# A change to a kernel

A Trainium2 kernel in Tile. Each change is traced through the code before it is run; then its result is given, and at the end why.

## The inputs

From the reference program:

~~~python
D_MODEL = 1024
BATCH = 1
SEQ = 512
DEPTH = 2
GRID_W = 64
CTX_LEN = 256
ROPE_THETA = 10000.0
EPS = 1e-6
Q_BLOCK = 128
MLA_HEADS = 4
MLA_Q_RANK = 256
MLA_KV_RANK = 128
MLA_NOPE = 64
MLA_ROPE = 32
MLA_V = 64
DIFF_HEADS = 4
DIFF_QK = 32
DIFF_V = 2 * DIFF_QK
GQA_HEADS = 8
GQA_KV_HEADS = 2
GQA_DIM = 64
GQA_GROUP = GQA_HEADS // GQA_KV_HEADS
MIX_WIDTH = MLA_HEADS * MLA_V + DIFF_HEADS * DIFF_V + GQA_HEADS * GQA_DIM
FFN_HIDDEN = -(-8 * D_MODEL // (3 * 256)) * 256
IN_SIZES = (
    MLA_Q_RANK,
    MLA_KV_RANK + MLA_ROPE,
    DIFF_HEADS * 2 * DIFF_QK,
    DIFF_HEADS * 2 * DIFF_QK,
    DIFF_HEADS * DIFF_V,
    GQA_HEADS * GQA_DIM,
    GQA_KV_HEADS * GQA_DIM,
    GQA_KV_HEADS * GQA_DIM,
)
IN_WIDTH = sum(IN_SIZES)
MLA_SCALE = 1.0 / math.sqrt(MLA_NOPE + MLA_ROPE)
DIFF_SCALE = 1.0 / math.sqrt(DIFF_QK)
GQA_SCALE = 1.0 / math.sqrt(GQA_DIM)
kernel_name = "hymba_style_mla_diff_gqa_dit_block"
_drawn_inputs = setup_inputs
def setup_inputs(seed: int = 0) -> dict:
    key = jax.random.key(seed)
    ks = iter(jax.random.split(key, 32))
    def nrm(shape, scale):
        return jax.random.normal(next(ks), shape, jnp.float32) * scale
    def gain(shape):
        return 1.0 + 0.05 * jax.random.normal(next(ks), shape, jnp.float32)
    D = D_MODEL
    return {
        "x": nrm((BATCH, SEQ, D), 1.0),
        "c": nrm((BATCH, D), 1.0),
        "ctx": nrm((BATCH, CTX_LEN, D), 1.0),
        "c_ctx": nrm((D,), 1.0),
        "w_ada": nrm((DEPTH, D, 6 * D), 0.5 * D ** -0.5),
        "b_ada": nrm((DEPTH, 6 * D), 0.01),
        "g_attn_pre": gain((DEPTH, D)),
        "g_attn_post": gain((DEPTH, D)),
        "w_in": nrm((DEPTH, D, IN_WIDTH), D ** -0.5),
        "g_mla_q": gain((DEPTH, MLA_Q_RANK)),
        "w_mla_qb": nrm((DEPTH, MLA_Q_RANK, MLA_HEADS * (MLA_NOPE + MLA_ROPE)), MLA_Q_RANK ** -0.5),
        "g_mla_kv": gain((DEPTH, MLA_KV_RANK)),
        "w_mla_kvb": nrm((DEPTH, MLA_KV_RANK, MLA_HEADS * (MLA_NOPE + MLA_V)), MLA_KV_RANK ** -0.5),
        "lambda_q1": nrm((DEPTH, DIFF_QK), 0.1),
        "lambda_k1": nrm((DEPTH, DIFF_QK), 0.1),
        "lambda_q2": nrm((DEPTH, DIFF_QK), 0.1),
        "lambda_k2": nrm((DEPTH, DIFF_QK), 0.1),
        "g_diff_sub": gain((DEPTH, DIFF_V)),
        "g_gqa_q": gain((DEPTH, GQA_DIM)),
        "g_gqa_k": gain((DEPTH, GQA_DIM)),
        "w_out": nrm((DEPTH, MIX_WIDTH, D), MIX_WIDTH ** -0.5),
        "g_ffn_pre": gain((DEPTH, D)),
        "g_ffn_post": gain((DEPTH, D)),
        "w_ffn_gate": nrm((DEPTH, D, FFN_HIDDEN), D ** -0.5),
        "w_ffn_up": nrm((DEPTH, D, FFN_HIDDEN), D ** -0.5),
        "w_ffn_down": nrm((DEPTH, FFN_HIDDEN, D), FFN_HIDDEN ** -0.5),
    }
def setup_inputs(seed=0):
    import zlib
    import numpy as np
    out = dict(_drawn_inputs(seed))
    spreads = {}
    factors = {'g_attn_pre': 3.248,
     'g_attn_post': 2.794,
     'g_mla_q': 8.0,
     'g_mla_kv': 7.177,
     'lambda_q1': 7.352,
     'lambda_k1': 8.0,
     'lambda_q2': 7.781,
     'lambda_k2': 6.442,
     'g_diff_sub': 3.172,
     'g_gqa_q': 8.0,
     'g_gqa_k': 8.0,
     'g_ffn_post': 2.901}
    for name, (base, spread) in spreads.items():
        noise = np.random.default_rng([zlib.crc32(name.encode()), seed]).standard_normal(out[name].shape)
        drawn = base * np.exp(spread * noise) if base else spread * noise
        out[name] = __import__('jax').numpy.asarray(drawn.astype(out[name].dtype))
    for name, factor in factors.items():
        out[name] = (out[name] * factor).astype(out[name].dtype)
    return out
~~~

## The kernel

This version passes the check below. Parts that the changes do not touch are left out, as marked.

~~~python
import math
from contextlib import ExitStack
import numpy as np
import concourse.bass as bass
import concourse.tile as tile
from concourse import mybir
from concourse._compat import with_exitstack
from concourse.masks import make_identity
F32 = mybir.dt.float32
F32R = mybir.dt.float32r
AF = mybir.ActivationFunctionType
ALU = mybir.AluOpType
AX = mybir.AxisListType
D = 1024
SEQ = 512
CTX = 256
DEPTH = 2
GRID_W = 64
EPS = 1e-6
FF = 2816
NH = FF // 128
NK = D // 128
NL = SEQ // 128
NT = NL + CTX // 128
T = SEQ + CTX
# ... lines 26 to 29 left out
C_DQ, C_DK, C_QM, N1W = 0, 256, 512, 896
C_GQ, C_GK, C_KN, N2W = 0, 512, 640, 896
Y_DIFF, Y_MLA, Y_GQA = 0, 512, 0
W_QA, W_KVA, W_DQ, W_DV, W_GQ, W_GK = 0, 256, 416, 928, 1184, 1696
def _body(nc, tc, es, I, out):
    def pool(name, bufs=1, **kw):
        return es.enter_context(tc.tile_pool(name=name, bufs=bufs, **kw))
    cst = pool("cst")
    stat = pool("stat", 10)
# ... lines 39 to 46 stand in the diff
    mm = nc.tensor.matmul
# ... lines 48 to 57 stand in the diff
    V.memset(mhalf, -0.5)
    sel = cst.tile([128, 2, 2], F32, name="sel")
    V.memset(sel, 0.0)
    V.memset(sel[:, 0, 0:1], 1.0)
    V.memset(sel[:, 1, 1:2], 1.0)
    ropeS = cst.tile([128, NL, 2, 16], F32, name="ropeS")
    ropeL = cst.tile([128, NL, 2, 32], F32, name="ropeL")
    sc = cst.tile([128, 2, NK], F32, name="sc")
    mod_d = [drp.tile([2, 6, D], F32, name=f"mod{l}") for l in range(DEPTH)]
    x_d = [drp.tile([T, D], F32, name=f"xd{i}") for i in range(3)]
    def x_src(stage, t):
        if stage == 0:
            return I["x"][0, t * 128:(t + 1) * 128, :] if t < NL else \
                I["ctx"][0, (t - NL) * 128:(t - NL + 1) * 128, :]
        return x_d[stage - 1][t * 128:(t + 1) * 128, :]
    def split_h(eng, out_h, src):
        if eng == "a":
            A.copy(out=out_h, in_=src)
        elif eng == "g":
            G.tensor_scalar(out=out_h, in0=src, scalar1=1.0, scalar2=0.0, op0=ALU.mult, op1=ALU.add)
        else:
            V.tensor_copy(out=out_h, in_=src)
    def split_l(out_l, src, h, eng="v"):
        e = V if eng == "v" else G
        e.tensor_tensor(out=out_l, in0=src, in1=h.bitcast(F32), op=ALU.subtract)
    def wunit(nk, n, parts, heng, leng="v", scale=None):
        st = ring.tile([128, 1024], F32, tag="st", name="st", bufs=2)
        stv = st[:, :nk * n].rearrange("p (k n) -> p k n", k=nk)
        for c0, c1, src in parts:
# ... lines 87 to 91 left out
        h = ring.tile([128, 1024], F32R, tag="wh", name="wh", bufs=4)
        lo = ring.tile([128, 1024], F32R, tag="wl", name="wl", bufs=4)
        split_h(heng, h[:, :nk * n], st[:, :nk * n])
        split_l(lo[:, :nk * n], st[:, :nk * n], h[:, :nk * n], leng)
        return (h[:, :nk * n].rearrange("p (k n) -> p k n", k=nk),
                lo[:, :nk * n].rearrange("p (k n) -> p k n", k=nk))
    def mm3(ps, a, b, start, stop):
        mm(ps, lhsT=a[0], rhs=b[0], start=start, stop=False)
        mm(ps, lhsT=a[0], rhs=b[1], start=False, stop=False)
        mm(ps, lhsT=a[1], rhs=b[0], start=False, stop=stop)
    def rms_inv(ss, n, width):
        v = stat.tile([128, 16], F32, tag="v", name="v")
        V.tensor_scalar(out=v[:, :n], in0=ss, scalar1=1.0 / width, scalar2=EPS, op0=ALU.mult, op1=ALU.add)
# ... lines 105 to 128 stand in the diff
        for s in range(nstr):
            mm(ps[:2, :], lhsT=sel[:, s, :], rhs=acc[s], start=(s == 0), stop=(s == nstr - 1))
        ada_post(l, v, c0, ps, rowt)
        yield
    def ada_post(l, v, c0, ps, rowt):
        g = {1: "g_attn_pre", 2: "g_attn_post", 4: "g_ffn_pre", 5: "g_ffn_post"}.get(v)
        for h in range(2):
            x0, x1 = c0 + h * 256, c0 + (h + 1) * 256
# ... lines 137 to 140 left out
            if g is not None:
                dma(out=gr, in_=I[g][l, x0:x1].partition_broadcast(2))
                if v in (1, 4):
                    V.scalar_tensor_tensor(out=row, in0=row, scalar=1.0, in1=gr, op0=ALU.add, op1=ALU.mult)
                else:
                    V.tensor_tensor(out=row, in0=row, in1=gr, op=ALU.mult)
            dma2(out=mod_d[l][:, v, x0:x1], in_=row)
    def load_mod(dst, l, s, v):
# ... lines 149 to 215 stand in the diff
        TQ = NQ * 128
        lam_init = 0.8 - 0.6 * math.exp(-0.3 * l)
        N1 = natp.tile([128, NT, N1W], F32, tag="nat", name="N1")
        N2 = natp.tile([128, NT, N2W], F32, tag="nat", name="N2")
        with ExitStack() as sa:
            att = sa.enter_context(tc.tile_pool(name=f"att{l}", bufs=1, reuse_waits="tile"))
            def a_qk(name, dt=F32R):
                return att.tile([128, T], dt, tag="qk", name=name, bufs=4)
            def a_P(name, dt=F32):
                return att.tile([128, T], dt, tag="P", name=name, bufs=5)
            def a_sm(name="sm"):
                return att.tile([128, 512], F32, tag="sm", name=name, bufs=2)
            def a_OT(name):
                return att.tile([128, T], F32, tag="OT", name=name, bufs=3)
            gd = att.tile([128, 64], F32, name="gd")
            ggq = att.tile([128, 64], F32, name="ggq")
            ggk = att.tile([128, 64], F32, name="ggk")
            gmq = att.tile([128, 2], F32, name="gmq")
            gmk = att.tile([128, 1], F32, name="gmk")
            lamt = a_OT("lamt")[:, :128].rearrange("p (i d) -> p i d", i=4)
            kpn = att.tile([128, NT, 32], F32, name="kpn")
# ... lines 237 to 254 left out
            Vg = att.tile([128, 6, 2, 2, 64], F32R, name="Vg")
            def rope(out4, src4, table, t, H, half, tmps):
                t1, t2 = (x[:, :H * 2 * half].rearrange("p (h a d) -> p h a d", h=H, a=2) for x in tmps)
                c = table[:, t, 0, :].unsqueeze(1).unsqueeze(1).to_broadcast([128, H, 2, half])
                s = table[:, t, 1, :].unsqueeze(1).to_broadcast([128, H, half])
                V.tensor_tensor(out=t1, in0=src4, in1=c, op=ALU.mult)
                V.tensor_tensor(out=t2[:, :, 0, :], in0=src4[:, :, 1, :], in1=s, op=ALU.mult)
                V.tensor_tensor(out=t2[:, :, 1, :], in0=src4[:, :, 0, :], in1=s, op=ALU.mult)
                G.tensor_tensor(out=out4[:, :, 0, :], in0=t1[:, :, 0, :], in1=t2[:, :, 0, :], op=ALU.subtract)
                G.tensor_tensor(out=out4[:, :, 1, :], in0=t1[:, :, 1, :], in1=t2[:, :, 1, :], op=ALU.add)
            def rot(ap, H):
                return ap.rearrange("p (h a d) -> p h a d", h=H, a=2)
            if l == 0:
                later = (x for v in (2, 3, 4) for c0 in (0, 512) for x in ada_mac(
# ... lines 269 to 425 stand in the diff
            LAT, CTXP = 0, 1
            def pieces(n):
                return [(0, n)] if n <= 4 else [(0, 3), (3, 6)]
            def prep(name, n, src, w, evac):
                items = []
                for a, b in pieces(n):
                    def f(a=a, b=b):
                        tr = ps_m(name)
                        for t in range(a, b):
                            nc.tensor.transpose(tr[:w, (t - a) * 128:(t - a + 1) * 128], src(t), ident)
                        evac(tr[:w, :(b - a) * 128], slice(a * 128, b * 128))
# ... lines 437 to 446 left out
                return ring.tile([128, 1024], F32R, tag="wh", name=name, bufs=4)
            def r_l(name):
                return ring.tile([128, 1024], F32R, tag="wl", name=name, bufs=4)
# ... lines 450 to 535 left out
                    def f(a=a, b=b):
                        tr = ps_m("trO")
                        for t in range(a, b):
                            nc.tensor.transpose(tr[:, (t - a) * 128:(t - a + 1) * 128], OT[:, t * 128:(t + 1) * 128],
                                                ident)
                        V.tensor_tensor(out=dst[:, a:b],
                                        in0=tr[:, :(b - a) * 128].rearrange("p (t j d) -> p t j d", t=b - a, j=2),
                                        in1=box["ri"][:, :, a:b].rearrange("p j t -> p t j").unsqueeze(3)
                                        .to_broadcast([128, b - a, 2, 64]), op=ALU.mult)
# ... lines 545 to 551 left out
                        ss = stat.tile([128, 16], F32, tag="ss", name="ss")
# ... lines 553 to 613 left out
                    ch, cl = (ring.tile([128, 1024], F32R, tag="st", name=x, bufs=2)[:, :512] for x in ("ch", "cl"))
# ... lines 615 to 690 left out
            while n < N or ready or due:
# ... lines 692 to 723 left out
                for _ in range(-(-len(side) // nl)):
                    side.pop(0)()
                if norms and not side:
                    norms.pop(0)()
                n += 1
# ... lines 729 to 754 stand in the diff
                for k in (2 * u, 2 * u + 1):
                    mm3(p, (yT[t][:, 0, k, :], yT[t][:, 1, k, :]), (w[0][:, k % 2, :], w[1][:, k % 2, :]),
                        k == 0, k == NK - 1)
            for u in range(4):
                w = w_o(u, 0)
                for t in range(NQ):
                    part(banks[t], t, u, w)
# ... lines 762 to 764 left out
            for t in range(NQ):
# ... lines 766 to 769 left out
                if t == 0:
                    gm, am, bm = md[:, 0], md[:, 1], md[:, 2]
                if t == NL:
                    gm, am, bm = md[:, 3], md[:, 4], md[:, 0]
                if t in (0, NL):
                    load_mod(gm, l, s, 2)
                    load_mod(am, l, s, 4)
                    load_mod(bm, l, s, 3)
# ... lines 778 to 783 stand in the diff
            fa = sf.enter_context(tc.tile_pool(name=f"fa{l}", bufs=8, reuse_waits="tile"))
            aT = []
            with ExitStack() as s1:
                f1 = s1.enter_context(tc.tile_pool(name=f"f1{l}", bufs=1, reuse_waits="tile"))
                def f1t(tag, bufs, w=512):
                    return lambda: f1.tile([128, w], F32, tag=tag, name=tag, bufs=bufs)
                later = iter(()) if last else (
# ... lines 791 to 793 left out
                for ch in range(NH // 2):
                    W = []
# ... lines 796 to 799 left out
                    for jj in range(2):
                        j = 2 * ch + jj
                        if j < 8:
                            a = fa.tile([128, T], F32, tag="a", name="a")
                        else:
                            q, r = divmod(j - 8, 7)
                            if r == 0:
# ... lines 807 to 813 stand in the diff
                        else:
                            groups = [[(0, 4)], [(4, 6)]] if j == 0 else [[(0, 4), (4, 6)]]
                        for grp in groups:
                            for gu in range(2):
                                for k in range(NK):
                                    wh, wl = W[gu][k // 4]
                                    w = [x[:, k % 4, jj * 128:(jj + 1) * 128] for x in (wh, wl)]
# ... lines 821 to 832 stand in the diff
                        next(later, None)
                        next(later, None)
                for _ in later:
                    pass
            with ExitStack() as s2:
                f2 = s2.enter_context(tc.tile_pool(name=f"f2{l}", bufs=1, reuse_waits="tile"))
                yh = f2.tile([128, NT, 512], F32, name="yh")
                md = [f2.tile([128, D], F32, name=f"md{i}") for i in range(3)]
                ss0 = stat.tile([128, 8], F32, tag="ss0", name="ss0", bufs=2)
                if not last:
                    hT = new_hT()
                half = NQ // 2
                for hf in range(2):
# ... lines 846 to 857 stand in the diff
                                                                              hf * 512:(hf + 1) * 512])], "a")
                            for kk in range(2):
                                k = 2 * u + kk
                                sps = []
                                for a in range(0, nb, half):
                                    sp = f2.tile([128, 2, T // 2], F32R, tag="sp", name="sp", bufs=4)
                                    w = half * 128
                                    src = aT[k][:, c0 + a * 128:c0 + a * 128 + w]
# ... lines 866 to 879 left out
                        for i, t in enumerate(ts_):
                            for x in ends:
                                prod(i, *x)
                            if hf == 0:
                                half0(acc[i], yh[:, t, :], ss0[:, t:t + 1])
                                continue
                            s = 0 if t < NL else 1
                            if t in (0, NL):
                                load_mod(md[0], l, s, 5)
                                if not last:
# ... lines 890 to 903 stand in the diff
        inv = (np.float32(10000.0) ** (-np.arange(quarter, dtype=np.float32) / np.float32(quarter))).astype(np.float32)
        t = np.arange(SEQ)
        row, col = (t // GRID_W).astype(np.float32), (t % GRID_W).astype(np.float32)
        ang = np.concatenate([row[:, None] * inv, col[:, None] * inv], axis=-1).astype(np.float32)
        cs = np.stack([np.cos(ang), np.sin(ang)], axis=1).astype(np.float32)
        return np.ascontiguousarray(cs.reshape(NL, 128, 2, rot // 2).transpose(1, 0, 2, 3))
# ... lines 910 to 934 left out
~~~

## The check

Each version is built for the chip and then run in the instruction-level simulator with its race detector on. The run must end, and the outputs must be finite and agree with the reference within bounds. A version can fail by a data race, a semaphore race, a deadlock, NaN or inf, wrong values, a read of memory that it has not written, or a refusal by the build. The simulator fills memory that was never written with NaN and refuses most reads of bytes that still belong to an earlier tile. Tile gives a tile its slot at its first write; tiles of one tag take their slots in the order in which the code first writes them, while other ready work may be reordered; a deadlock over slots is found when the kernel is built.

## Change 1, to the kernel above

~~~diff
--- before.py
+++ after.py
@@ -39,8 +39,6 @@
     ring = pool("ring")
     natp = pool("natp", 2)
     arp = pool("arp", 1)
-    psp = pool("psp", 2, space=bass.MemoryType.PSUM)
-    pmp = pool("pmp", 4, space=bass.MemoryType.PSUM)
     drp = pool("drp", 1, space=bass.MemoryType.DRAM)
     dma = nc.sync.dma_start
     dma2 = nc.gpsimd.dma_start
@@ -48,10 +46,17 @@
     V = nc.vector
     A = nc.scalar
     G = nc.gpsimd
+    psum = {}
+    def psum_scope(stack, name, singles, doubles=0):
+        e = stack.enter_context(tc.tile_pool(name=name, bufs=1, reuse_waits="tile", space=bass.MemoryType.PSUM))
+        psum["m"] = lambda n: e.tile([128, 512], F32, tag="m", name=n, bufs=singles)
+        psum["s"] = lambda n: e.tile([128, 1024], F32, tag="s", name=n, bufs=doubles)
     def ps_s(name):
-        return psp.tile([128, 1024], F32, tag="s", name=name)
+        return psum["s"](name)
     def ps_m(name):
-        return pmp.tile([128, 512], F32, tag="m", name=name)
+        return psum["m"](name)
+    gst = ExitStack()
+    psum_scope(gst, "psg0", 8)
     ident = cst.tile([128, 128], F32, name="ident")
     make_identity(nc, ident)
     mhalf = cst.tile([128, 16], F32, name="mhalf")
@@ -105,24 +110,21 @@
         r = stat.tile([128, 16], F32, tag="r", name="r")
         G.tensor_tensor(out=r[:, :n], in0=v[:, :n], in1=mhalf[:, :n], op=ALU.pow)
         return r
-    def ada_native(l, v, c0, rowt, stt):
-        ps = ps_m(f"ada{l}{v}")
-        for k in range(NK):
-            st = stt()
-            dma(out=st, in_=I["w_ada"][l, k * 128:(k + 1) * 128, v * D + c0:v * D + c0 + 512])
-            mm(ps[:2, :], lhsT=sc[:, :, k], rhs=st, start=(k == 0), stop=(k == NK - 1))
-        ada_post(l, v, c0, ps, rowt)
+    def w_ada(l, v, c0, k):
+        return I["w_ada"][l, k * 128:(k + 1) * 128, v * D + c0:v * D + c0 + 512]
+    def mac(acc, st, k):
+        for s, a in enumerate(acc):
+            c = sc[:, s, k:k + 1]
+            if k == 0:
+                V.tensor_scalar(out=a, in0=st, scalar1=c, scalar2=None, op0=ALU.mult)
+            else:
+                V.scalar_tensor_tensor(out=a, in0=st, scalar=c, in1=a, op0=ALU.mult, op1=ALU.add)
     def ada_mac(l, v, c0, nstr, rowt, stt, acct):
         acc = [acct() for _ in range(nstr)]
         for k in range(NK):
             st = stt()
-            dma(out=st, in_=I["w_ada"][l, k * 128:(k + 1) * 128, v * D + c0:v * D + c0 + 512])
-            for s in range(nstr):
-                c = sc[:, s, k:k + 1]
-                if k == 0:
-                    V.tensor_scalar(out=acc[s], in0=st, scalar1=c, scalar2=None, op0=ALU.mult)
-                else:
-                    V.scalar_tensor_tensor(out=acc[s], in0=st, scalar=c, in1=acc[s], op0=ALU.mult, op1=ALU.add)
+            dma(out=st, in_=w_ada(l, v, c0, k))
+            mac(acc, st, k)
             if k in (2, 5):
                 yield
         ps = ps_m("adr")
@@ -149,67 +151,108 @@
         dma(out=dst, in_=mod_d[l][s, v, :].partition_broadcast(128))
     def new_hT():
         return arp.tile([128, 2, NT, NK, 128], F32R, tag="ar", name="hT")
-    def make_hT(hT, t, xt, tmp, a_mod, b_mod):
+    def row_inv(parts, junk):
         ss = stat.tile([128, 16], F32, tag="ss", name="ss")
-        A.activation(out=tmp, in_=xt, func=AF.Square, accum_out=ss[:, 0:1])
-        r = rms_inv(ss[:, 0:1], 1, D)
-        V.scalar_tensor_tensor(out=tmp, in0=xt, scalar=r[:, 0:1], in1=a_mod, op0=ALU.mult, op1=ALU.mult)
-        V.tensor_tensor(out=tmp, in0=tmp, in1=b_mod, op=ALU.add)
-        tr = ps_s("trx")
-        for k in range(NK):
-            nc.tensor.transpose(tr[:, k * 128:(k + 1) * 128], tmp[:, k * 128:(k + 1) * 128], ident)
-        trv = tr.rearrange("p (k n) -> p k n", k=NK)
-        split_h("a", hT[:, 0, t], trv)
-        split_l(hT[:, 1, t], trv, hT[:, 0, t])
+        for i, x in enumerate(parts):
+            A.activation(out=junk[i], in_=x, func=AF.Square, scale=1.0 / 32, accum_out=ss[:, i:i + 1])
+        return mean_inv(ss[:, 0:1], ss[:, 1:2] if len(parts) > 1 else None)
+    def mean_inv(a, b=None):
+        v = stat.tile([128, 16], F32, tag="v", name="v")
+        if b is None:
+            V.tensor_scalar(out=v[:, 0:1], in0=a, scalar1=EPS, scalar2=None, op0=ALU.add)
+        else:
+            V.tensor_scalar(out=v[:, 0:1], in0=a, scalar1=b, scalar2=EPS, op0=ALU.add, op1=ALU.add)
+        r = stat.tile([128, 16], F32, tag="r", name="r")
+        G.tensor_tensor(out=r[:, 0:1], in0=v[:, 0:1], in1=mhalf[:, 0:1], op=ALU.pow)
+        return r
+    def make_hT(hT, t, xs, tmp, a_mod, b_mod, r=None):
+        halves = [slice(0, 512), slice(512, 1024)]
+        if r is None:
+            r = row_inv(xs, [tmp[:, c] for c in halves])
+        for x, c in zip(xs, halves):
+            V.scalar_tensor_tensor(out=tmp[:, c], in0=x, scalar=r[:, 0:1], in1=a_mod[:, c], op0=ALU.mult, op1=ALU.mult)
+            G.tensor_tensor(out=tmp[:, c], in0=tmp[:, c], in1=b_mod[:, c], op=ALU.add)
+        for i in range(2):
+            tr = ps_m("trx")
+            for k in range(4):
+                nc.tensor.transpose(tr[:, k * 128:(k + 1) * 128], tmp[:, (4 * i + k) * 128:(4 * i + k + 1) * 128], ident)
+            trv = tr.rearrange("p (k n) -> p k n", k=4)
+            ks = slice(4 * i, 4 * i + 4)
+            split_h("a", hT[:, 0, t, ks], trv)
+            split_l(hT[:, 1, t, ks], trv, hT[:, 0, t, ks])
     def half0(ps, yh0, ss):
         A.copy(out=yh0, in_=ps)
-        A.activation(out=ps, in_=ps, func=AF.Square, accum_out=ss)
-    def residual(t, ps, yh0, ss0, g_mod, stage, dst, xt, nx):
+        A.activation(out=ps, in_=ps, func=AF.Square, scale=1.0 / 32, accum_out=ss)
+    def residual(t, ps, yh0, ss0, g_mod, stage, dst, xt, nx, fast=False):
         dma(out=xt, in_=x_src(stage, t))
         ss = stat.tile([128, 16], F32, tag="ss", name="ss")
-        A.activation(out=nx[:, 512:1024], in_=ps, func=AF.Square, accum_out=ss[:, 0:1])
-        V.tensor_tensor(out=ss[:, 1:2], in0=ss[:, 0:1], in1=ss0, op=ALU.add)
-        r = rms_inv(ss[:, 1:2], 1, D)
-        V.scalar_tensor_tensor(out=nx[:, 512:1024], in0=ps, scalar=r[:, 0:1], in1=g_mod[:, 512:1024],
-                               op0=ALU.mult, op1=ALU.mult)
-        V.scalar_tensor_tensor(out=nx[:, 0:512], in0=yh0, scalar=r[:, 0:1], in1=g_mod[:, 0:512],
-                               op0=ALU.mult, op1=ALU.mult)
-        G.tensor_tensor(out=nx, in0=nx, in1=xt, op=ALU.add)
-        if dst is not None:
-            dma2(out=dst, in_=nx)
+        A.activation(out=nx[1], in_=ps, func=AF.Square, scale=1.0 / 32, accum_out=ss[:, 0:1])
+        r = mean_inv(ss[:, 0:1], ss0)
+        for i, y in ((1, ps), (0, yh0)):
+            c = slice(512 * i, 512 * (i + 1))
+            V.scalar_tensor_tensor(out=nx[i], in0=y, scalar=r[:, 0:1], in1=g_mod[:, c], op0=ALU.mult, op1=ALU.mult)
+            e = V if fast else G
+            e.tensor_tensor(out=nx[i], in0=nx[i], in1=xt[:, c], op=ALU.add)
+            if dst is not None:
+                dma2(out=dst[:, c], in_=nx[i])
     with ExitStack() as s0:
         e0 = s0.enter_context(tc.tile_pool(name="e0", bufs=1, reuse_waits="tile"))
+        ones = e0.tile([128, 128], F32, name="ones")
+        V.memset(ones, 1.0)
+        selr = e0.tile([2, 2, 128], F32, name="selr")
+        for i in range(2):
+            V.tensor_copy(out=selr[:, i, :], in_=ident[0:2, i:i + 1].to_broadcast([2, 128]))
         crow = e0.tile([16, 128], F32, name="crow")
         dma(out=crow[0:8], in_=I["c"][0].rearrange("(k p) -> k p", p=128))
         dma(out=crow[8:16], in_=I["c_ctx"].rearrange("(k p) -> k p", p=128))
         psc = ps_m("psc")
         nc.tensor.transpose(psc[:, 0:16], crow, ident[:16, :16])
         A.activation(out=sc.rearrange("p s k -> p (s k)"), in_=psc[:, 0:16], func=AF.Silu)
-        def rowt():
-            return e0.tile([128, 768], F32, tag="row", name="row", bufs=4)
-        def stt():
-            return e0.tile([128, 512], F32, tag="st0", name="st0", bufs=6)
-        mac = (x for c0 in (0, 512) for x in ada_mac(0, 1, c0, 2, rowt, stt, lambda: e0.tile(
-            [128, 512], F32, tag="acc0", name="acc0", bufs=2)))
+        def bc(name, src):
+            t = e0.tile([128, D], F32, name=name)
+            dma(out=t, in_=src.partition_broadcast(128))
+            return t
+        am, bm = ([e0.tile([128, D], F32, name=f"{n}{s}") for s in range(2)] for n in "ab")
+        xts, rinv = {}, {}
+        def load_x(t):
+            xts[t] = e0.tile([128, D], F32, tag="x", name="xt", bufs=3)
+            dma(out=xts[t], in_=x_src(0, t))
         for c0 in (0, 512):
-            next(mac)
-            ada_native(0, 0, c0, rowt, stt)
-            next(mac)
-            next(mac)
+            acc = [e0.tile([128, 512], F32, tag="acc0", name="acc0", bufs=3) for _ in range(2)]
+            ps = ps_m("ada")
+            for k in range(NK):
+                for v in (1, 0):
+                    st = e0.tile([128, 512], F32, tag="st0", name="st0", bufs=5)
+                    dma(out=st, in_=w_ada(0, v, c0, k))
+                    if v:
+                        mac(acc, st, k)
+                    else:
+                        mm(ps[:2, :], lhsT=sc[:, :, k], rhs=st, start=(k == 0), stop=(k == NK - 1))
+            if c0 == 0:
+                gb, b1, b0 = bc("gb", I["g_attn_pre"][0]), bc("b1", I["b_ada"][0, D:2 * D]), bc("b0", I["b_ada"][0, 0:D])
+                V.tensor_scalar(out=b1, in0=b1, scalar1=1.0, scalar2=None, op0=ALU.add)
+                load_x(0)
+            c = slice(c0, c0 + 512)
+            row = e0.tile([2, 512], F32, tag="row", name="row", bufs=2)
+            A.copy(out=row, in_=ps[:2, :])
+            for s in range(2):
+                pa = ps_m("adb")
+                mm(pa, lhsT=ones, rhs=acc[s], start=True, stop=True)
+                V.tensor_tensor(out=am[s][:, c], in0=pa, in1=b1[:, c], op=ALU.add)
+                G.tensor_tensor(out=am[s][:, c], in0=am[s][:, c], in1=gb[:, c], op=ALU.mult)
+                pb = ps_m("adb")
+                mm(pb, lhsT=selr[:, s, :], rhs=row, start=True, stop=True)
+                V.tensor_tensor(out=bm[s][:, c], in0=pb, in1=b0[:, c], op=ALU.add)
         dma(out=ropeS, in_=I["rope_s"])
         dma(out=ropeL, in_=I["rope_l"])
         hT = new_hT()
-        for s in range(2):
-            am = e0.tile([128, D], F32, name=f"am{s}", tag="am", bufs=2)
-            bm = e0.tile([128, D], F32, name=f"bm{s}", tag="bm", bufs=2)
-            for t in (range(NL) if s == 0 else range(NL, NT)):
-                xt = e0.tile([128, D], F32, tag="x", name="xt", bufs=3)
-                dma(out=xt, in_=x_src(0, t))
-                if t in (0, NL):
-                    load_mod(am, 0, s, 1)
-                    load_mod(bm, 0, s, 0)
-                tmp = e0.tile([128, D], F32, tag="xtmp", name="xtmp", bufs=2)
-                make_hT(hT, t, xt, tmp, am, bm)
+        for t in range(NT):
+            if t:
+                load_x(t)
+            tmp = e0.tile([128, D], F32, tag="xtmp", name="xtmp", bufs=2)
+            s = 0 if t < NL else 1
+            xs = [xts[t][:, 0:512], xts[t][:, 512:1024]]
+            make_hT(hT, t, xs, tmp, am[s], bm[s])
     for l in range(DEPTH):
         last = l == DEPTH - 1
         NQ = NL if last else NT
@@ -269,157 +312,157 @@
                     0, v, c0, 2, lambda: a_P("row"), lambda: a_qk("ast", F32)[:, :512], a_sm))
             else:
                 later = iter(())
-            def gemm_chunk(parts_of, n, toks, cols_of, evac, side=True, outer=False):
-                def step(ws, u, t, p, c0, c1):
-                    wh, wl = ws[u]
-                    for k in (2 * u, 2 * u + 1):
-                        mm3(p, (hT[:, 0, t, k, :], hT[:, 1, t, k, :]), (wh[:, k % 2, c0:c1], wl[:, k % 2, c0:c1]),
-                            k == 0, k == NK - 1)
-                def done(t, p):
-                    raw = a_OT("raw")[:, :n]
-                    A.copy(out=raw[:, :p.shape[1]], in_=p)
-                    evac(t, raw)
-                    if side:
-                        next(later, None)
-                def bank(i, t, box={}):
-                    c0, c1 = cols_of(t)
-                    if i >= 4:
-                        return ps_m("pin")[:, :c1 - c0], c0, c1
-                    if i % 2 == 0:
-                        box[0] = ps_s("pin")
-                    return box[0][:, i % 2 * 512:i % 2 * 512 + c1 - c0], c0, c1
-                ws = []
-                if outer:
-                    ws = [wunit(2, n, parts_of(u), "a", "g") for u in range(4)]
-                    for t in toks:
-                        c0, c1 = cols_of(t)
-                        p = ps_m("pin")[:, :c1 - c0]
-                        for u in range(4):
-                            step(ws, u, t, p, c0, c1)
-                        done(t, p)
-                    return
-                for u in range(4):
-                    ws.append(wunit(2, n, parts_of(u), "a", "g"))
-                    for i, t in enumerate(toks):
-                        if u == 0:
-                            if i == 0:
-                                banks = []
-                            banks.append(bank(i, t))
-                        step(ws, u, t, *banks[i])
-                        if u == 3:
-                            done(t, banks[i][0])
+            toks = list(range(NT))
             def w_cols(u, c0, c1):
                 return I["w_in"][l, u * 256:(u + 1) * 256, c0:c1]
-            toks = list(range(NT))
+            def rms_rope(x, H, g, t):
+                sq = a_P("rr")[:, 0:H * 64]
+                A.activation(out=sq, in_=x, func=AF.Square)
+                ss = stat.tile([128, 16], F32, tag="ss", name="ss")
+                hd = lambda y: y.rearrange("p (h d) -> p h d", h=H)
+                V.tensor_reduce(out=ss[:, :H], in_=hd(sq), axis=AX.X, op=ALU.add)
+                r = rms_inv(ss[:, :H], H, 64)
+                V.tensor_tensor(out=hd(x), in0=hd(x), in1=r[:, :H].unsqueeze(2).to_broadcast([128, H, 64]), op=ALU.mult)
+                G.tensor_tensor(out=hd(x), in0=hd(x), in1=g.unsqueeze(1).to_broadcast([128, H, 64]), op=ALU.mult)
+                if t < NL:
+                    rope(rot(x, H), rot(x, H), ropeL, t, H, 32, (a_P("rr1"), a_P("rr2")))
+            def evac_gq(t, p):
+                x = N2[:, t, C_GQ:C_GQ + 512]
+                A.copy(out=x, in_=p)
+                rms_rope(x, 8, ggq, t)
+            def evac_v(t, p):
+                pd = p[:, 0:256].rearrange("p (h d) -> p h d", h=4)
+                pg = p[:, 384:512].rearrange("p (h d) -> p h d", h=2)
+                vt, gt = Vd[t // 2][:, t % 2], Vg[:, t]
+                x = N2[:, t, C_GK:C_GK + 128]
+                A.copy(out=x, in_=p[:, 256:384])
+                split_h("a", vt[:, :, 0, :], pd)
+                split_h("a", gt[:, :, 0, :], pg)
+                split_l(vt[:, :, 1, :], pd, vt[:, :, 0, :])
+                split_l(gt[:, :, 1, :], pg, gt[:, :, 0, :])
+                rms_rope(x, 2, ggk, t)
             def evac_a(t, p):
                 ctx_k = last and t >= NL
-                o = 0 if not ctx_k else -160
-                junk = a_P("junk")
+                o = 0 if ctx_k else 160
+                x, y, z = N1[:, t, C_QM:C_QM + 256], N2[:, t, C_KN:C_KN + 128], kpn[:, t, :]
                 ss = stat.tile([128, 16], F32, tag="ss", name="ss")
                 v = stat.tile([128, 16], F32, tag="v", name="v")
                 r = stat.tile([128, 16], F32, tag="r", name="r")
-                A.activation(out=junk[:, 0:128], in_=p[:, 256 + o:384 + o], func=AF.Square, accum_out=ss[:, 1:2])
+                A.copy(out=y, in_=p[:, 0:128])
+                A.copy(out=z, in_=p[:, 128:160])
+                if not ctx_k:
+                    A.copy(out=x, in_=p[:, 160:416])
+                junk = a_P("junk")
+                A.activation(out=junk[:, 0:128], in_=y, func=AF.Square, accum_out=ss[:, 1:2])
                 V.tensor_scalar(out=v[:, 1:2], in0=ss[:, 1:2], scalar1=1.0 / 128, scalar2=EPS,
                                 op0=ALU.mult, op1=ALU.add)
-                lo = 1
                 if not ctx_k:
-                    A.activation(out=junk[:, 128:384], in_=p[:, 0:256], func=AF.Square, accum_out=ss[:, 0:1])
+                    A.activation(out=junk[:, 128:384], in_=x, func=AF.Square, accum_out=ss[:, 0:1])
                     V.tensor_scalar(out=v[:, 0:1], in0=ss[:, 0:1], scalar1=1.0 / 256, scalar2=EPS,
                                     op0=ALU.mult, op1=ALU.add)
-                    lo = 0
+                lo = 1 if ctx_k else 0
                 G.tensor_tensor(out=r[:, lo:2], in0=v[:, lo:2], in1=mhalf[:, lo:2], op=ALU.pow)
                 if not ctx_k:
-                    A.activation(out=N1[:, t, C_QM:C_QM + 256], in_=p[:, 0:256], func=AF.Copy, scale=r[:, 0:1])
-                V.tensor_scalar(out=N2[:, t, C_KN:C_KN + 128], in0=p[:, 256 + o:384 + o], scalar1=r[:, 1:2],
-                                scalar2=None, op0=ALU.mult)
-                pe = p[:, 384 + o:416 + o]
+                    V.tensor_scalar(out=x, in0=x, scalar1=r[:, 0:1], scalar2=None, op0=ALU.mult)
+                V.tensor_scalar(out=y, in0=y, scalar1=r[:, 1:2], scalar2=None, op0=ALU.mult)
                 if t < NL:
-                    rope(rot(kpn[:, t, :], 1), rot(pe, 1), ropeS, t, 1, 16,
-                         (junk[:, 384:416], junk[:, 416:448]))
-                else:
-                    V.tensor_copy(out=kpn[:, t, :], in_=pe)
-            gemm_chunk(lambda u: [(0, 416, w_cols(u, W_QA, W_QA + 416))], 416, toks,
-                       lambda t: (160, 416) if last and t >= NL else (0, 416), evac_a, side=False, outer=True)
-            wq = wunit(2, 384, [(0, 384, I["w_mla_qb"][l])], "a", "g", gmq)
-            wkv = wunit(1, 512, [(0, 512, I["w_mla_kvb"][l])], "a", "g", gmk)
-            def transposed(cols, nt, h_out, l_out, src, scale=None):
-                w = cols[1] - cols[0]
-                tr = ps_s("trq")
-                for t in range(nt):
-                    nc.tensor.transpose(tr[:w, t * 128:(t + 1) * 128], src[:, t, cols[0]:cols[1]], ident)
-                split_h("a", h_out[:w, :nt * 128], tr[:w, :nt * 128])
-                split_l(l_out[:w, :nt * 128], tr[:w, :nt * 128], h_out[:w, :nt * 128])
-            qaT = [(a_qk("qaTh"), a_qk("qaTl")) for _ in range(2)]
-            for k in range(2):
-                transposed((C_QM + k * 128, C_QM + (k + 1) * 128), NQ, qaT[k][0], qaT[k][1], N1)
-            ckT = (a_P("ckTh", F32R), a_P("ckTl", F32R))
-            transposed((C_KN, C_KN + 128), NT, ckT[0], ckT[1], N2)
-            for t in range(NQ):
-                p = ps_m("pqm")[:, :384]
+                    rope(rot(z, 1), rot(z, 1), ropeS, t, 1, 16, (junk[:, 384:416], junk[:, 416:448]))
+            def evac_dqk(t, p):
+                if last and t >= NL:
+                    A.copy(out=N1[:, t, C_DK:C_DK + 256], in_=p)
+                    return
+                x = N1[:, t, C_DQ:C_DQ + 512]
+                A.copy(out=x, in_=p)
+                if t < NL:
+                    rope(rot(x, 16), rot(x, 16), ropeS, t, 16, 16, (a_P("ropa"), a_P("ropb")))
+            def mla_proj(wq, wkv):
+                def transposed(src, c0, nt, hl):
+                    for a in range(0, nt, 3):
+                        b = min(a + 3, nt)
+                        tr = ps_m("trq")
+                        for t in range(a, b):
+                            nc.tensor.transpose(tr[:, (t - a) * 128:(t - a + 1) * 128], src[:, t, c0:c0 + 128], ident)
+                        c = slice(a * 128, b * 128)
+                        split_h("a", hl[0][:, c], tr[:, :(b - a) * 128])
+                        split_l(hl[1][:, c], tr[:, :(b - a) * 128], hl[0][:, c])
+                qaT = [(a_qk("qaTh"), a_qk("qaTl")) for _ in range(2)]
+                ckT = (a_P("ckTh", F32R), a_P("ckTl", F32R))
+                transposed(N2, C_KN, NT, ckT)
                 for k in range(2):
-                    mm3(p, [x[:, t * 128:(t + 1) * 128] for x in qaT[k]], [x[:, k, :] for x in wq], k == 0, k == 1)
-                pv = p.rearrange("p (h d) -> p h d", h=4)
-                qv = N1[:, t, C_QM:C_QM + 384].rearrange("p (h d) -> p h d", h=4)
-                if t < NL:
-                    A.copy(out=qv[:, :, 0:64], in_=pv[:, :, 0:64])
-                    tm = a_OT("ropt")
-                    rope(qv[:, :, 64:96].rearrange("p h (a d) -> p h a d", a=2),
-                         pv[:, :, 64:96].rearrange("p h (a d) -> p h a d", a=2), ropeS, t, 4, 16,
-                         (tm[:, 0:128], tm[:, 128:256]))
-                else:
-                    A.copy(out=qv, in_=pv)
-            for t in range(NT):
-                p = ps_m("pkv")
-                mm3(p, [x[:, t * 128:(t + 1) * 128] for x in ckT], [x[:, 0, :] for x in wkv], True, True)
-                pv = p.rearrange("p (h d) -> p h d", h=4)
-                A.copy(out=N2[:, t, C_KN:C_KN + 256].rearrange("p (h d) -> p h d", h=4), in_=pv[:, :, 0:64])
-                vt = Vm[t // 2][:, t % 2]
-                A.copy(out=vt[:, :, 0, :], in_=pv[:, :, 64:128])
-                split_l(vt[:, :, 1, :], pv[:, :, 64:128], vt[:, :, 0, :])
-            def evac_dqk(t, p):
-                if t < NL:
-                    tm1, tm2 = a_P("ropa"), a_P("ropb")
-                    rope(rot(N1[:, t, C_DQ:C_DQ + 512], 16), rot(p, 16), ropeS, t, 16, 16, (tm1, tm2))
-                elif last:
-                    V.tensor_copy(out=N1[:, t, C_DK:C_DK + 256], in_=p[:, :256])
-                else:
-                    V.tensor_copy(out=N1[:, t, C_DQ:C_DQ + 512], in_=p)
-            gemm_chunk(lambda u: [(0, 512, w_cols(u, W_DQ, W_DQ + 512))], 512, toks,
-                       lambda t: (256, 512) if last and t >= NL else (0, 512), evac_dqk)
-            def rms_rope(dst, p, H, g, t):
-                n = H * 64
-                tm = a_P("rr")
-                sq = tm[:, 0:n]
-                A.activation(out=sq, in_=p, func=AF.Square)
-                ss = stat.tile([128, 16], F32, tag="ss", name="ss")
-                hd = lambda x: x.rearrange("p (h d) -> p h d", h=H)
-                V.tensor_reduce(out=ss[:, :H], in_=hd(sq), axis=AX.X, op=ALU.add)
-                r = rms_inv(ss[:, :H], H, 64)
-                V.tensor_tensor(out=hd(sq), in0=hd(p), in1=r[:, :H].unsqueeze(2).to_broadcast([128, H, 64]),
-                                op=ALU.mult)
-                gb = g.unsqueeze(1).to_broadcast([128, H, 64])
-                if t < NL:
-                    G.tensor_tensor(out=hd(sq), in0=hd(sq), in1=gb, op=ALU.mult)
-                    rope(rot(dst, H), rot(sq, H), ropeL, t, H, 32, (a_P("rr1"), a_P("rr2")))
-                else:
-                    G.tensor_tensor(out=hd(dst), in0=hd(sq), in1=gb, op=ALU.mult)
-            def evac_v(t, p):
-                pd = p[:, 0:256].rearrange("p (h d) -> p h d", h=4)
-                vt = Vd[t // 2][:, t % 2]
-                split_h("v", vt[:, :, 0, :], pd)
-                split_l(vt[:, :, 1, :], pd, vt[:, :, 0, :], "g")
-                pg = p[:, 384:512].rearrange("p (h d) -> p h d", h=2)
-                split_h("v", Vg[:, t, :, 0, :], pg)
-                split_l(Vg[:, t, :, 1, :], pg, Vg[:, t, :, 0, :], "g")
-                rms_rope(N2[:, t, C_GK:C_GK + 128], p[:, 256:384], 2, ggk, t)
-            gemm_chunk(lambda u: [(0, 256, w_cols(u, W_DV, W_DV + 256)), (256, 512, w_cols(u, W_GK, W_GK + 256))],
-                       512, toks, lambda t: (0, 512), evac_v)
-            def evac_gq(t, p):
-                rms_rope(N2[:, t, C_GQ:C_GQ + 512], p, 8, ggq, t)
-            gemm_chunk(lambda u: [(0, 512, w_cols(u, W_GQ, W_GQ + 512))], 512, toks[:NQ],
-                       lambda t: (0, 512), evac_gq)
+                    transposed(N1, C_QM + k * 128, NQ, qaT[k])
+                for t in range(NT):
+                    p = ps_m("pkv")
+                    q = slice(t * 128, (t + 1) * 128)
+                    mm3(p, [x[:, q] for x in ckT], [x[:, 0, :] for x in wkv], True, True)
+                    pv = p.rearrange("p (h d) -> p h d", h=4)
+                    A.copy(out=N2[:, t, C_KN:C_KN + 256].rearrange("p (h d) -> p h d", h=4), in_=pv[:, :, 0:64])
+                    vt = Vm[t // 2][:, t % 2]
+                    split_h("a", vt[:, :, 0, :], pv[:, :, 64:128])
+                    split_l(vt[:, :, 1, :], pv[:, :, 64:128], vt[:, :, 0, :])
+                    if t >= NQ:
+                        continue
+                    p = ps_m("pqm")[:, :384]
+                    for k in range(2):
+                        mm3(p, [x[:, q] for x in qaT[k]], [x[:, k, :] for x in wq], k == 0, k == 1)
+                    x = N1[:, t, C_QM:C_QM + 384]
+                    A.copy(out=x, in_=p)
+                    if t < NL:
+                        pe = x.rearrange("p (h d) -> p h d", h=4)[:, :, 64:96].rearrange("p h (a d) -> p h a d", a=2)
+                        tm = a_OT("ropt")
+                        rope(pe, pe, ropeS, t, 4, 16, (tm[:, 0:128], tm[:, 128:256]))
+            chunks = [
+                (512, lambda u: [(0, 512, w_cols(u, W_GQ, W_GQ + 512))], toks[:NQ], None, evac_gq),
+                (512, lambda u: [(0, 256, w_cols(u, W_DV, W_DV + 256)), (256, 512, w_cols(u, W_GK, W_GK + 256))],
+                 toks, None, evac_v),
+                (416, lambda u: [(0, 160, w_cols(u, W_KVA, W_KVA + 160)), (160, 416, w_cols(u, W_QA, W_QA + 256))],
+                 toks, (0, 160), evac_a),
+                (512, lambda u: [(0, 512, w_cols(u, W_DQ, W_DQ + 512))], toks, (256, 512), evac_dqk),
+            ]
+            loads = [lambda c=c, u=u: wunit(2, c[0], c[1](u), "a", "g") for c in chunks for u in range(4)]
+            loads[14:14] = [lambda: wunit(2, 384, [(0, 384, I["w_mla_qb"][l])], "a", "g", gmq),
+                            lambda: wunit(1, 512, [(0, 512, I["w_mla_kvb"][l])], "a", "g", gmk)]
+            ws = [f() for f in loads[:4]]
+            loads = loads[4:]
+            def used():
+                if loads:
+                    ws.append(loads.pop(0)())
+            def step(w, u, t, p, c0, c1):
+                for k in (2 * u, 2 * u + 1):
+                    mm3(p, (hT[:, 0, t, k, :], hT[:, 1, t, k, :]), (w[0][:, k % 2, c0:c1], w[1][:, k % 2, c0:c1]),
+                        k == 0, k == NK - 1)
+            for ci, (n, _, ts_, ctx_cols, evac) in enumerate(chunks):
+                cols = [ctx_cols if last and t >= NL and ctx_cols else (0, n) for t in ts_]
+                if ci == 0:
+                    for i, t in enumerate(ts_):
+                        p = ps_m("pin")[:, :n]
+                        for u in range(4):
+                            step(ws[u], u, t, p, 0, n)
+                            if i == len(ts_) - 1:
+                                used()
+                        evac(t, p)
+                    ws = ws[4:]
+                    continue
+                banks = []
+                for u in range(4):
+                    if ci == 3 and u == 2:
+                        wq, wkv = ws.pop(0), ws.pop(0)
+                        mla_proj(wq, wkv)
+                        used()
+                        used()
+                    w = ws.pop(0)
+                    for i, (t, (c0, c1)) in enumerate(zip(ts_, cols)):
+                        if u == 0:
+                            banks.append(ps_m("pin")[:, :c1 - c0])
+                        step(w, u, t, banks[i], c0, c1)
+                        if u == 3:
+                            evac(t, banks[i])
+                        if i % 2:
+                            next(later, None)
+                    used()
             for _ in later:
                 pass
+            gst.close()
+            psum_scope(sa, f"psa{l}", 4, 2)
             ar = arp.tile([128, 12, 1024], F32R, tag="ar", name="PT").rearrange("p a b -> p (a b)")
             PT = ar[:, 0:9216].rearrange("p (s i k q) -> p s i k q", s=3, i=2, k=6)
             EX = ar[:, 9216:12288].rearrange("p (s q) -> p s q", s=4)
@@ -729,26 +772,28 @@
             for f in side + norms:
                 f()
         with ExitStack() as so:
+            gst = ExitStack()
+            psum_scope(gst, f"psg{l + 1}", 8)
             op = so.enter_context(tc.tile_pool(name=f"op{l}", bufs=1, reuse_waits="tile"))
             yT = []
             srcs = [(N1, Y_MLA), (N1, Y_MLA + 128), (N1, Y_DIFF), (N1, Y_DIFF + 128)] + \
                 [(N2, Y_GQA + 128 * i) for i in range(4)]
             for t in range(NQ):
-                tr = ps_s("try")
-                for k, (n, c) in enumerate(srcs):
-                    nc.tensor.transpose(tr[:, k * 128:(k + 1) * 128], n[:, t, c:c + 128], ident)
                 y = op.tile([128, 2, NK, 128], F32R, tag="yT", name="yT", bufs=6)
-                trv = tr.rearrange("p (k n) -> p k n", k=NK)
-                split_h("a", y[:, 0], trv)
-                split_l(y[:, 1], trv, y[:, 0])
+                for i in range(2):
+                    tr = ps_m("try")
+                    for k, (n, c) in enumerate(srcs[4 * i:4 * i + 4]):
+                        nc.tensor.transpose(tr[:, k * 128:(k + 1) * 128], n[:, t, c:c + 128], ident)
+                    trv = tr.rearrange("p (k n) -> p k n", k=4)
+                    ks = slice(4 * i, 4 * i + 4)
+                    split_h("a", y[:, 0, ks], trv)
+                    split_l(y[:, 1, ks], trv, y[:, 0, ks])
                 yT.append(y)
             yh = natp.tile([128, NT, 512], F32, tag="nat", name="yh")
             md = natp.tile([128, 5, D], F32, tag="nat", name="md")
             ss0 = stat.tile([128, 8], F32, tag="ss0", name="ss0", bufs=2)
             hT = new_hT()
-            banks = [ps_s("po") for _ in range(2)]
-            banks = [x[:, i * 512:(i + 1) * 512] for x in banks for i in range(2)] + \
-                [ps_m("po") for _ in range(NQ - 4)]
+            banks = [ps_m("po") for _ in range(NQ)]
             def w_o(u, hf):
                 return wunit(2, 512, [(0, 512, I["w_out"][l, u * 256:(u + 1) * 256, hf * 512:(hf + 1) * 512])], "a", "g")
             def part(p, t, u, w):
@@ -778,6 +823,7 @@
                 xt = op.tile([128, D], F32, tag="x", name="xt", bufs=4)
                 nx = op.tile([128, D], F32, tag="x", name="nx", bufs=4)
                 st = 2 * l
+                nx = [nx[:, 0:512], nx[:, 512:1024]]
                 residual(t, p, yh[:, t, :], ss0[:, t:t + 1], gm, st, x_d[st][t * 128:(t + 1) * 128, :], xt, nx)
                 make_hT(hT, t, nx, xt, am, bm)
         with ExitStack() as sf:
@@ -807,7 +853,7 @@
                                 an = natp.tile([128, 7, T], F32, tag="nat", name="an")
                             a = an[:, r, :]
                         aT.append(a)
-                        ps = ps_s("gu")
+                        ps = [ps_m("gu") for _ in range(2)]
                         pc = ps_m("guc") if not last else None
                         if last:
                             groups = [[(0, 2)], [(2, 4)]] if j == 0 else [[(0, 4)]]
@@ -821,12 +867,12 @@
                                     for i, (wi, hi) in enumerate(((0, 0), (0, 1), (1, 0))):
                                         for a0, a1 in grp:
                                             o = pc[:, gu * 256:(gu + 1) * 256] if a0 == NL else \
-                                                ps[:, gu * 512 + a0 * 128:gu * 512 + a1 * 128]
+                                                ps[gu][:, a0 * 128:a1 * 128]
                                             mm(o, lhsT=w[wi], rhs=hT[:, hi, a0:a1, k, :], start=(k == 0 and i == 0),
                                                stop=(k == NK - 1 and i == 2))
                         tmp = f1.tile([128, T], F32, tag="silu", name="silu", bufs=2)
-                        A.activation(out=tmp[:, :512], in_=ps[:, 0:512], func=AF.Silu)
-                        V.tensor_tensor(out=a[:, :512], in0=tmp[:, :512], in1=ps[:, 512:1024], op=ALU.mult)
+                        A.activation(out=tmp[:, :512], in_=ps[0], func=AF.Silu)
+                        V.tensor_tensor(out=a[:, :512], in0=tmp[:, :512], in1=ps[1], op=ALU.mult)
                         if not last:
                             A.activation(out=tmp[:, 512:768], in_=pc[:, 0:256], func=AF.Silu)
                             V.tensor_tensor(out=a[:, 512:768], in0=tmp[:, 512:768], in1=pc[:, 256:512], op=ALU.mult)
@@ -846,12 +892,7 @@
                     passes = [list(range(NQ))] if hf == 0 else [list(range(half)), list(range(half, NQ))]
                     for ts_ in passes:
                         nb = len(ts_)
-                        acc = []
-                        for i in range(0, min(nb - 1, 4), 2):
-                            s_ = ps_s("acc")
-                            acc += [s_[:, 0:512], s_[:, 512:1024]]
-                        while len(acc) < nb:
-                            acc.append(ps_m("acc"))
+                        acc = [ps_m("acc") for _ in range(nb)]
                         c0 = ts_[0] * 128
                         def operands(u):
                             wh, wl = wunit(2, 512, [(0, 512, I["w_ffn_down"][l, u * 256:(u + 1) * 256,
@@ -890,14 +931,19 @@
                                     load_mod(md[1], l + 1, s, 1)
                                     load_mod(md[2], l + 1, s, 0)
                             xt = f2.tile([128, D], F32, tag="x", name="xt", bufs=3)
-                            nx = f2.tile([128, D], F32, tag="x", name="nx", bufs=3)
+                            if ts_[0]:
+                                nx = [fa.tile([128, T], F32, tag="a", name="nx")[:, :512] for _ in range(2)]
+                            else:
+                                nx = f2.tile([128, D], F32, tag="x", name="nx", bufs=3)
+                                nx = [nx[:, 0:512], nx[:, 512:1024]]
                             if last:
                                 dst = out[0, t * 128:(t + 1) * 128, :]
                             else:
                                 dst = x_d[1][t * 128:(t + 1) * 128, :] if t < NL else None
-                            residual(t, acc[i], yh[:, t, :], ss0[:, t:t + 1], md[0], 2 * l + 1, dst, xt, nx)
+                            residual(t, acc[i], yh[:, t, :], ss0[:, t:t + 1], md[0], 2 * l + 1, dst, xt, nx, last)
                             if not last:
                                 make_hT(hT, t, nx, xt, md[1], md[2])
+    gst.close()
 def _rope_consts():
     def table(rot):
         quarter = rot // 4
~~~

### Trace

1. The diff in order, without judgement.
 - Pools: `psp` (2 double banks) and `pmp` (4 banks) go. `psum_scope` opens pools per phase: tag "m" with `singles` slots, tag "s" with `doubles`.
 - `ada_native` goes; `w_ada` and `mac` are added.
 - `row_inv`, `mean_inv`, `make_hT`, `half0` and `residual` work on 512-column halves, with Square scaled by 1/32.
 - e0 adds `ones`, `selr`, `bc` tiles (`gb`, `b1`, `b0`), four untagged `am`/`bm` tiles, and tags "x", "acc0", "st0", "row", "xtmp".
 - Layer front: chunk order gq, v, a, dqk; weight prefetch list `loads`; `mla_proj` inside chunk 3; evacuations copy to N1/N2 and work in place; then `gst.close()` and `psa{l}`.
 - Out-projection: "try" in two banks, `NQ` "po" banks, `nx` as halves.
 - FFN: "gu" as two banks, `acc` all singles, `nx` of the second pass from `fa` tag "a".

2. PSUM totals. psg0 is 8 × 1 = 8 banks; psa is 4 + 2 × 2 = 8; psg1 and psg2 are 8 each. `gst.close()` precedes `psum_scope(sa, ...)`, so the totals never add. "s" in the psg pools has 0 slots, and no printed `ps_s` call remains in those phases. Lines 762-764 and 766-769 are left out and not guessed at.

3. Scaling. (x/32)² = x²/1024, so two half sums add up to the mean over D = 1024. `half0` and `residual` both use it, and `mean_inv(ss[:, 0:1], ss0)` adds the halves, then EPS. Values agree.

4. Weight queue. `loads` has 16 + 2 = 18 entries, with wq and wkv at 14 and 15. Four are loaded first and chunk 0 loads four more. At chunk 3, `ws` = 12, 13, wq, wkv. After u=0 and u=1 it is wq, wkv, 16, 17. The two pops give wq and wkv, then `w = ws.pop(0)` gives 16. Tag "wh" has 4 slots, and each new unit comes after the last use of an older one. Closed.

5. Chunk banks. Chunk 3 holds 6 "pin" banks while `mla_proj` rotates trq, pkv and pqm through the 2 left, each evacuated at once. `qaT` takes 4 of 4 "qk" slots, and `later` is not advanced inside `mla_proj`. No cycle arises here.

6. Evacuations. Chunk a has KV columns at 0:160 and Q columns at 160:416. `(0, 160)` for the context in the last layer matches `p[:, 0:128]` and `p[:, 128:160]`. Rope in place: `t1` and both halves of `t2` are computed from the source before the first write of `out4`, so aliasing is harmless. `split_l` on PSUM uses the Vector engine; no GpSimd operand is in PSUM, which that engine cannot access (the Trainium skill, "PSUM — Partial Sum Buffer").

7. `fa` reuse. aT[0..7] hold all 8 "a" slots. The `nx` tiles appear only when `ts_[0]` is nonzero, in the second pass of hf=1, the last reader of aT. `hf == 0` has `ts_[0] = 0`. The casts into "sp" stand ahead of the evacuation loop as far as printed. Nothing found.

8. e0 arithmetic. `selr[p, i, :]` = ident[p, i], so `mm(pb, lhsT=selr[:, s, :], rhs=row)` broadcasts row s. `ones` sums acc over partitions. `(pa + b1) * gb`, with b1 raised by 1, is the old scale row. mod_d[0] rows 0 and 1 lose their writer, but their only layer-0 reads were the removed `load_mod(am, 0, s, 1)` and `load_mod(bm, 0, s, 0)`. Values would be right.

9. e0 slots, tagged tiles. "acc0" has 3: the second c0 takes the third, then waits for old acc[0], whose reader is the `pa` matmul already emitted. "st0" has 5, with each tile read directly after its load. "x" has 3, "xtmp" 2. All clear.

10. e0 slots, untagged tiles. The pool is opened with `bufs=1`. `bc` makes `t = e0.tile([128, D], F32, name=name)`, with names "gb", "b1", "b0". The other line is `am, bm = ([e0.tile([128, D], F32, name=f"{n}{s}") for s in range(2)] for n in "ab")`, which gives the names a0, a1, b0, b1. So "b0" names both the bias tile and bm[0], and "b1" names both the other bias tile and bm[1]. Do equal names share a slot?

11. A tile with no `tag` or `offset` takes its name as its default tag, and tiles of one tag share `bufs` slots. The passing code fits this: `md = [f2.tile([128, D], F32, name=f"md{i}") for i in range(3)]` keeps three tiles live in a `bufs=1` pool, made by one call site with differing names. The old am and bm tiles, meant to rotate, carried explicit tags. Here the tags "b0" and "b1" each have one slot and two tiles.

12. First trip, c0 = 0. First writes: the `bc` DMAs fill gb, b1 and b0, so bias b1 takes slot "b1" and bias b0 takes slot "b0". At s = 0, am[0] = a0 is written into its own slot. Then `V.tensor_tensor(out=bm[s][:, c], in0=pb, in1=b0[:, c], op=ALU.add)` is the first write of bm[0] and needs slot "b0". That slot is free only after every accessor of bias b0. One accessor is this same instruction, through `in1=b0[:, c]`; others are the s = 1 trip and both trips at c0 = 512. The instruction waits for itself.

13. At s = 1, bm[1] needs slot "b1", while bias b1 is still read at c0 = 512 by `V.tensor_tensor(out=am[s][:, c], in0=pa, in1=b1[:, c], op=ALU.add)`. That read follows in program order and belongs to b1's release. It is a second cycle.

14. Could reordering help? No: the reader and the writer in step 12 are one instruction. Could both tiles coexist by size? No: slots are counted by `bufs`, here 1. Nothing else would refuse the sharing earlier.

15. Space. e0 without sharing is 71680 bytes: 512 + 1024 + 512 + 12288 + 16384 + 12288 + 6144 + 10240 + 4096 + 8192. The att pool, with Vd and Vm as three tiles each of [128, 2, 4, 2, 64] by their indexing, comes to about 73 KB beside the same outer pools, so e0 is not the peak. With the slots shared it is 8192 bytes less.

16. Weighing. Every other place closes on the printed lines. The name collision on "b0" gives a slot wait that the holder's own reader can never satisfy, on every schedule, and it is met while the slots are assigned at build. The expected result is a deadlock found by the build. The remaining doubt is whether equal names without a tag really share a slot.

Verdict before the run: it deadlocks (chance of passing: 8 in 100).

### Result

The version deadlocked.

~~~text
DeadlockException: Deadlock detected!
Tile b0_112 (needed by I-190, InstTensorTensor from kernel.py::245) is waiting for a slot of tag 'b0' (without tag= or offset=, a tile's tag is its name) of pool 'e0' (bufs=1); all of that tag's slots are held by b0_177.
Tile xtmp_332 (needed by I-334, InstActivation from kernel.py::157) is waiting for a slot of tag 'xtmp' (without tag= or offset=, a tile's tag is its name) of pool 'e0' (bufs=2); all of that tag's slots are held by xtmp_276, xtmp_304.
Tile xt_414 (needed by I-415, InstDMACopy from kernel.py::219) is waiting for a slot of tag 'x' of pool 'e0' (bufs=3); all of that tag's slots are held by xt_330, xt_358, xt_386.
If the tiles on a line above must be live at the same time, raise bufs= for their tag or give some of them another tag.
  line 977, in kernel: with tile.TileContext(nc) as tc:
~~~

## Trying a fix

Steps 10 to 13 found this fault. The message's `b0_112`, needed by I-190, is bm[0], and `b0_177` is the bias tile that holds the one slot of tag 'b0'. The xtmp and xt lines wait behind that. The biases need names of their own, "b1" included.

~~~diff
--- before.py
+++ after.py
@@ -230,5 +230,5 @@
                         mm(ps[:2, :], lhsT=sc[:, :, k], rhs=st, start=(k == 0), stop=(k == NK - 1))
             if c0 == 0:
-                gb, b1, b0 = bc("gb", I["g_attn_pre"][0]), bc("b1", I["b_ada"][0, D:2 * D]), bc("b0", I["b_ada"][0, 0:D])
+                gb, b1, b0 = bc("gb", I["g_attn_pre"][0]), bc("bias1", I["b_ada"][0, D:2 * D]), bc("bias0", I["b_ada"][0, 0:D])
                 V.tensor_scalar(out=b1, in0=b1, scalar1=1.0, scalar2=None, op0=ALU.add)
                 load_x(0)
~~~

With tags "bias1" and "bias0", all seven full-width constant tiles of e0 have their own slots, so bm[0] and bm[1] wait for nobody. The pool grows by 8192 bytes to the 71680 of step 15, likely below the attention phase's total. The risk left is a second fault in the large rewrite after e0, in the slot order of the weight ring or the attention phase, that the early deadlock hid. Chance of passing: 77 in 100.

The patched version passed the check.

The run confirms the cause and that the larger pool fits; no chip ran it. The patch cures the fault for the check and gives up no part of the change; it ends the sharing, at 8192 bytes more. Renaming the `am`/`bm` tiles would do too. The "b1" half was not tested alone. In "Steps 10 to 13 found this fault", step 13 shows no cycle. "likely below the attention phase's total" guessed at left-out lines.

## Why change 1 failed

By the message, a tile without `tag=` or `offset=` is tagged by its name, so untagged tiles of equal name in one pool share that tag's `bufs` slots, whichever helper makes them. One slot cannot serve two tiles when the second tile's first write reads the first. Before the change, `am` and `bm` had tags of their own with `bufs=2`, and `e0` held no `bc` tiles.

On a chip. The build stops while the instructions are being ordered, so no program exists and nothing reaches a chip.

The trace in hindsight. The trace's verdict was right, by the real cause. Steps 10 to 12 decided it.

Step 13 is false: "It is a second cycle." The last reader of bias b1 writes `am`, does not depend on bm[1], and ready work may be reordered, so the slot can be freed. The message lists no "b1" wait. Its "x" holders suggest that the tiles of t = 0 and 1 were released, which needs both halves of am[0] and so bias b1's read at c0 = 512 for s = 0.

Step 1 is wrong to say that `e0` adds the tags "x", "acc0", "st0", "row" and "xtmp": the removed lines already used them, and the change gives "acc0" and "st0" other slot counts and "row" a smaller tile and fewer slots.

Step 15's space sum for `e0` recounts to 71680 bytes, but its att figure guessed the unprinted Vd and Vm shapes, and step 7 rested partly on left-out lines. The first run settled the doubt about equal untagged names.

To carry over. When a change adds untagged tiles to a pool, expand every f-string name and compare it with names passed through helpers such as `bc`. If more tiles match than `bufs` gives slots, check whether the later tile's first write reads the tile whose slot it needs, or whether any other use of that tile must wait for this write.
